# A change to a kernel

A Trainium2 kernel in Tile for eight cores. Each change is traced through the code before it is run; then its result is given, and at the end why.

## The inputs

From the reference program:

~~~python
D_MODEL = 2048
BATCH = 1
SEQ = 256
DEPTH = 1
SSD_WIDTH = D_MODEL
SSD_HEADDIM = 64
SSD_HEADS = SSD_WIDTH // SSD_HEADDIM
SSD_GROUPS = 4
SSD_STATE = 128
SSD_CONV_K = 3
SSD_CHUNK = 128
SC_WIDTH = D_MODEL
SC_GROUPS = 32
SC_CONV_K = 3
MIX_WIDTH = SSD_WIDTH + SC_WIDTH
XBC_WIDTH = SSD_WIDTH + 2 * SSD_GROUPS * SSD_STATE
IN_COLS = SSD_WIDTH + XBC_WIDTH + 2 * SSD_HEADS + 3 * SC_WIDTH
PEER_HEADS = 8
N_KEYS = 128
N_EXPERTS = N_KEYS * N_KEYS
PEER_TOPK = 16
D_QUERY = 512
PEER_TOKEN_BLOCK = 128
DEEPNORM_ALPHA = (2.0 * DEPTH) ** 0.25
DEEPNORM_BETA = (8.0 * DEPTH) ** -0.25
NORM_EPS = 1e-5
DT_MIN = 0.001
DT_MAX = 0.1
A_MIN = 1.0
A_MAX = 16.0
kernel_name = 'hymba_bissd_shortconv_peer_deepnorm_adaln'
_drawn_inputs = setup_float32
def setup_float32(seed: int = 0) -> dict:
    key = jax.random.key(0)
    ks = jax.random.split(key, 24)
    f32 = jnp.float32
    L = DEPTH
    def nrm(k, shape, std):
        return jax.random.normal(k, shape, f32) * std
    def dt_bias(k):
        dt = jnp.exp(jax.random.uniform(k, (L, SSD_HEADS), f32, math.log(DT_MIN), math.log(DT_MAX)))
        return dt + jnp.log(-jnp.expm1(-dt))
    return {
        'x': nrm(ks[0], (BATCH, SEQ, D_MODEL), 1.0),
        'c': nrm(ks[1], (BATCH, D_MODEL), 1.0),
        'w_ada': nrm(ks[2], (L, D_MODEL, 6 * D_MODEL), D_MODEL ** -0.5),
        'b_ada': nrm(ks[3], (L, 6 * D_MODEL), 0.01),
        'w_in': nrm(ks[4], (L, D_MODEL, IN_COLS), D_MODEL ** -0.5),
        'conv_ssd_w': nrm(ks[5], (L, SSD_CONV_K, XBC_WIDTH), SSD_CONV_K ** -0.5),
        'conv_ssd_b': nrm(ks[6], (L, XBC_WIDTH), 0.01),
        'dt_bias_f': dt_bias(ks[7]),
        'dt_bias_b': dt_bias(ks[8]),
        'a_log_f': jnp.log(jax.random.uniform(ks[9], (L, SSD_HEADS), f32, A_MIN, A_MAX)),
        'a_log_b': jnp.log(jax.random.uniform(ks[10], (L, SSD_HEADS), f32, A_MIN, A_MAX)),
        'd_skip': 1.0 + nrm(ks[11], (L, SSD_HEADS), 0.02),
        'ssd_norm_g': 1.0 + nrm(ks[12], (L, SSD_WIDTH), 0.02),
        'short_conv_w': nrm(ks[13], (L, SC_CONV_K, SC_WIDTH), SC_CONV_K ** -0.5),
        'sc_norm_g': 1.0 + nrm(ks[14], (L, SC_WIDTH), 0.02),
        'w_out': nrm(ks[15], (L, MIX_WIDTH, D_MODEL), DEEPNORM_BETA * MIX_WIDTH ** -0.5),
        'ln1_g': 1.0 + nrm(ks[16], (L, D_MODEL), 0.02),
        'ln1_b': nrm(ks[17], (L, D_MODEL), 0.01),
        'w_query': nrm(ks[18], (L, D_MODEL, PEER_HEADS * D_QUERY), D_MODEL ** -0.5),
        'sub_keys': nrm(ks[19], (L, PEER_HEADS, 2, N_KEYS, D_QUERY // 2), (D_QUERY // 2) ** -0.5),
        'expert_u': nrm(ks[20], (L, N_EXPERTS, D_MODEL), D_MODEL ** -0.5),
        'expert_v': nrm(ks[21], (L, N_EXPERTS, D_MODEL), DEEPNORM_BETA),
        'ln2_g': 1.0 + nrm(ks[22], (L, D_MODEL), 0.02),
        'ln2_b': nrm(ks[23], (L, D_MODEL), 0.01),
    }
def setup_float32(seed=0):
    import zlib
    import numpy as np
    out = dict(_drawn_inputs(seed))
    spreads = {}
    factors = {'conv_ssd_b': 6.164,
     'd_skip': 19.173,
     'ssd_norm_g': 3.68,
     'sc_norm_g': 3.991,
     'ln2_g': 7.794,
     'ln2_b': 16.216,
     'ln1_b': 2.725}
    for name, (base, spread) in spreads.items():
        noise = np.random.default_rng([zlib.crc32(name.encode()), seed]).standard_normal(out[name].shape)
        drawn = base * np.exp(spread * noise) if base else spread * noise
        out[name] = jnp.asarray(drawn.astype(out[name].dtype))
    for name, factor in factors.items():
        out[name] = (out[name] * factor).astype(out[name].dtype)
    return out
def setup_inputs():
    return {k: jnp.asarray(v).astype(jnp.bfloat16) for k, v in setup_float32(0).items()}
~~~

## The kernel

This version passes the check below. Parts that the changes do not touch are left out, as marked.

~~~python
import concourse.bass as bass
from concourse import mybir
from concourse.masks import make_identity
F32 = mybir.dt.float32
BF = mybir.dt.bfloat16
U32 = mybir.dt.uint32
ALU = mybir.AluOpType
ACT = mybir.ActivationFunctionType
AX = mybir.AxisListType
GROUPS = [list(range(8))]
NST = 7
ALPHA = 2.0 ** 0.25
# ... lines 13 to 24 left out
def _body(tc, ins, outs, dbg=None):
    nc = tc.nc
    V, S, G, T, SY = nc.vector, nc.scalar, nc.gpsimd, nc.tensor, nc.sync
    def dump(name, ap):
        if dbg and name in dbg:
            SY.dma_start(out=dbg[name][:], in_=ap)
    loads = []
    DEPTH = 3
    def after(i, j):
        tc.add_manual_dep(
            i.ins,
            j.ins.name,
            mybir.DependencyInfo(mybir.DependencyClass.Sync, mybir.DependencyReason.DATA),
            reason="bounded load queue",
        )
    def load(out, in_, gate=None):
# ... lines 41 to 47 left out
    def bc(ap, axis, shape):
        return ap.unsqueeze(axis).to_broadcast(shape)
    def gather(out_ap, in_ap, pattern, kind="repeat"):
        with tc.collective(replica_groups=GROUPS, shared_outs=[out_ap], sems=1) as cc:
            (recv,) = cc.sems
            inc = cc.remote_dma_broadcast_einops(out_ap, in_ap, remote_sem=recv, **{kind: pattern})
            cc.wait_inc(recv, inc, acquire=[out_ap])
    class Gathers:
        def __init__(self, *outs_):
            self.outs = outs_
        def __enter__(self):
            self.cm = tc.collective(replica_groups=GROUPS, shared_outs=list(self.outs), sems=len(self.outs))
            self.cc = self.cm.__enter__()
            self.incs = {}
            return self
        def send(self, n, in_ap, pattern, kind="repeat"):
            self.incs[n] = self.cc.remote_dma_broadcast_einops(self.outs[n], in_ap, remote_sem=self.cc.sems[n], **{kind: pattern})
        def __exit__(self, *exc):
            if exc[0] is None:
                for n in range(len(self.outs)):
                    self.cc.wait_inc(self.cc.sems[n], self.incs[n], acquire=[self.outs[n]])
            return self.cm.__exit__(*exc)
    from contextlib import ExitStack
    es = ExitStack()
    with es:
        pool = lambda n, b=1: es.enter_context(tc.sbuf_pool(name=n, bufs=b))
        cst = pool("cst")
# ... lines 75 to 77 left out
        ps = es.enter_context(tc.psum_pool(name="ps", bufs=1))
        eg = tc.sbuf_pool(name="early", bufs=2)
        tmp = eg.__enter__()
        def w8(name):
            return wp.tile([128, 16, 256], BF, name=name, tag="w8")
        def big(name, shape=(128, 8, 512)):
            return s8.tile(list(shape), BF, name=name, tag="s8")
        def mm(shape=(128, 512), dt=F32):
            return ps.tile(list(shape), dt, name="mm", tag="mm", bufs=4)
        def kload(t, src, gate=None):
            for h in range(2):
                g = gate[h] if isinstance(gate, tuple) else gate
                load(t[:, h * 8 : h * 8 + 8, :], src[h * 1024 : h * 1024 + 1024, :].rearrange("(k p) c -> p k c", p=128), g)
        def trp(shape, dt=BF):
            return ps.tile(list(shape), dt, name="tr", tag="tr", bufs=2)
        def sml(shape, dt=F32):
            return ps.tile(list(shape), dt, name="sm", tag="sm", bufs=2)
        crow = cst.tile([16, 128], BF, name="crow")
        SY.dma_start(out=crow[:], in_=ins["c"][0].rearrange("(k p) -> k p", p=128))
# ... lines 97 to 101 left out
        SY.dma_start(out=brow[:], in_=ins["b_ada"][0].rearrange("(m c) -> m c", m=6)[:, bass.ds(pid * 256, 256)])
        def ada(m, gate=None):
            t = w8(f"wa{m}")
            kload(t, ins["w_ada"][0][:, bass.ds(pid * 256 + m * 2048, 256)], gate)
            return t
        wa = {}
        for m in (1, 0):
            wa[m] = ada(m)
        load(x_sb[:, 1, :], ins["x"][0][128:256, :])
        idf = cst.tile([128, 128], F32, name="idf")
        make_identity(nc, idf[:])
        idb = cst.tile([128, 128], BF, name="idb")
        V.tensor_copy(idb[:], idf[:])
# ... lines 115 to 117 left out
        lrow = cst.tile([32, 256], BF, name="lrow")
        wdt = cst.tile([128, 16, 8], BF, name="wdt")
        cw, cb = ins["conv_ssd_w"][0], ins["conv_ssd_b"][0]
        own = bass.ds(pid * 256, 256)
        small = []
        def gl(out, in_):
            small.append(G.dma_start(out=out, in_=in_))
        for n, k in enumerate(("dt_bias_f", "dt_bias_b", "a_log_f", "a_log_b", "d_skip")):
            gl(rowt[:, 4 * n : 4 * n + 4], ins[k][:, bass.ds(pid * 4, 4)])
        SY.dma_start(out=vec[0:3, :], in_=cw[:, own])
        SY.dma_start(out=vec[3:4, :], in_=cb[own].unsqueeze(0))
        SY.dma_start(out=vec[9:12, 0:128], in_=cw[:, bass.ds(pid * 128 + 2048, 128)])
        SY.dma_start(out=vec[12:13, 0:128], in_=cb[bass.ds(pid * 128 + 2048, 128)].unsqueeze(0))
        SY.dma_start(out=vec[4:5, :], in_=ins["ssd_norm_g"][:, own])
        SY.dma_start(out=vec[5:8, :], in_=ins["short_conv_w"][0][:, own])
        SY.dma_start(out=vec[8:9, :], in_=ins["sc_norm_g"][:, own])
# ... lines 134 to 137 left out
        G.affine_select(out=mL, in_=mL, pattern=[[-1, 128]], compare_op=ALU.is_ge, fill=0.0, base=0, channel_multiplier=1)
        dm = cst.tile([128, 2, 128], BF, name="dm")
        V.tensor_scalar(dm[:], tri[:], -1.0, 1.0, ALU.mult, ALU.add)
        sel = cst.tile([24, 8], BF, name="sel")
        self_ = cst.tile([24, 8], F32, name="self_")
        V.tensor_tensor(self_[:], idf[0:24, 0:8], idf[0:24, 8:16], ALU.add)
        V.tensor_tensor(sel[:], self_[:], idf[0:24, 16:24], ALU.add)
        idbig = cst.tile([128, 128], BF, name="idbig")
        V.tensor_scalar(idbig[:], idf[:], 1.0e30, None, ALU.mult)
        onesb = cst.tile([128, 128], BF, name="onesb")
# ... lines 148 to 153 stand in the diff
        V.memset(blk[64:128, 64:128], 1.0)
        epsc = cst.tile([128, 3], F32, name="epsc")
        for n, e in enumerate((512 * EPS, 64 * EPS, EPS)):
            V.memset(epsc[:, n : n + 1], e)
        def rsqrt(out, in_, n):
            S.activation(out, in_, ACT.Ln, bias=epsc[:, n : n + 1])
            S.activation(out, out, ACT.Exp, scale=-0.5)
        E = mybir.EngineType
        es.enter_context(tc.manual_schedule(engines={E.PE, E.Activation, E.DVE}))
        pc = trp([128, 16])
        T.transpose(pc[:], crow[:], idb[0:16, 0:16])
# ... lines 165 to 168 left out
        S.activation(ce[:], ce[:], ACT.Exp, scale=-1.0)
        cd = cst.tile([128, 16], F32, name="cd")
        V.tensor_scalar(cd[:], ce[:], 1.0, None, ALU.add)
# ... lines 172 to 175 left out
        V.tensor_scalar(cn[:], cg[:], -1.0, 1.0, ALU.mult, ALU.add)
        V.tensor_tensor(ce[:], ce[:], cn[:], ALU.mult)
        V.tensor_tensor(ce[:], ce[:], cg[:], ALU.add)
# ... lines 179 to 182 left out
        V.tensor_tensor(sc2[:, :, 1], cs[:], sc2[:, :, 0], ALU.subtract)
        bT = cst.tile([128, 6, 2], F32, name="bT")
        pv = trp([128, 2, 6])
        for ct in range(2):
            T.transpose(pv[:, ct, :], brow[:, ct * 128 : ct * 128 + 128], idb[0:6, 0:6])
        V.tensor_copy(bT[:].rearrange("p m c -> p c m"), pv[:])
        def modcol(m, out):
            p = sml([128, 2, 2])
            for ct in range(2):
                for k in range(16):
                    T.matmul(p[:, ct, :], wa[m][:, k, ct * 128 : ct * 128 + 128], sc2[:, k, :], start=k == 0, stop=k == 15)
            t = cst.tile([128, 2], F32, name=f"modt{m}")
            V.tensor_reduce(t[:], p[:], AX.X, ALU.add)
            return V.scalar_tensor_tensor(out, t[:], 1.0 if m in (1, 4) else 0.0, bT[:, m, :], ALU.add, ALU.add)
        xT = big("xT", (128, 16, 256))
        def x_tr(t):
            for a8 in range(2):
                p = trp([128, 8, 128])
                for a in range(8):
                    T.transpose(p[:, a, :], x_sb[:, t, (a8 * 8 + a) * 128 : (a8 * 8 + a + 1) * 128], idb[:])
# ... lines 203 to 222 left out
        def win(name, pieces, gate=None):
# ... lines 224 to 233 left out
        for o, off in ((0, O_DT), (4, O_DT + 32)):
# ... lines 235 to 242 left out
        for a in range(16):
            R, ct = a // 2, a % 2
# ... lines 245 to 249 left out
        xown = cst.tile([128, 16, 32], F32, name="xown")
# ... lines 251 to 263 left out
        def proj(w, c0, n=128):
# ... lines 265 to 268 left out
        def silu(out, src, scale=1.0):
# ... lines 270 to 289 left out
        for ct in range(2):
# ... lines 291 to 323 left out
        wa[2] = ada(2)
        wo = []
        for half in range(2):
            t = w8(f"wo{half}")
            tv = t[:].rearrange("p a b -> p (a b)").rearrange("p (k d) -> p k d", k=4)
            for q in (1, 0):
                src = ins["w_out"][0][bass.ds(pid * 256 + q * 2048, 256), half * 1024 : half * 1024 + 1024]
# ... lines 331 to 393 left out
        pys = [ps.tile([128, 256], F32, name="py", tag="tr", bufs=2) for _ in range(2)]
# ... lines 395 to 412 left out
        def accum(h, d, mt):
            c, hh = h // 2, h % 2
            for k, (a, b, i, l) in enumerate(BLK[d]):
                T.matmul(
# ... lines 417 to 421 left out
                    skip_group_check=True,
# ... lines 423 to 426 left out
        for h in range(4):
            Ls = [decay(h, d) for d in range(2)]
            if h == 0:
                do_gc(0)
                pcb = mm((128, 2, 256))
                for i in range(2):
                    T.matmul(pcb[:, i, :], bcs[0][:, i * 128 : i * 128 + 128], bcs[1][:], start=True, stop=True)
                S.copy(cbm[:, 0, 0:256], pcb[:, 0, :])
                V.tensor_copy(cbm[:, 1, 128:384], pcb[:, 1, :])
                S.copy(cbm[:, 0, 256:384], pcb[:, 1, 128:256])
# ... lines 437 to 442 left out
            if h == 1:
                modcol(2, m3[:])
                gather(e3[:], m3[:], "R p f -> S p R f")
            if h % 2:
                c = h // 2
                yv = tmp.tile([128, 256], F32, name="yv")
                V.scalar_tensor_tensor(yv[:], xsf[:, c, :], dcol[:, c : c + 1], pys[c][:], ALU.mult, ALU.add)
                V.scalar_tensor_tensor(yg[:, c, :], yv[:], 0.5, sz[:, c, :], ALU.mult, ALU.mult)
                S.activation(ysq[:, c, :], yg[:, c, :], ACT.Square)
        S.preload_act_table_set("natural_log_exp_and_others")
        ev = lambda c: V.tensor_copy if c == "V" else S.copy
        ut, us_, utp = {}, {}, {}
        def u_load(ii, gate=None):
            us_[ii] = st.tile([128, 2048], BF, name="us", tag="st")
            load(us_[ii][:], ins["expert_u"][0][ii * 128 : ii * 128 + 128, :], gate)
        def u_trp(ii):
            utp[ii] = [trp([128, 8, 128]) for _ in range(2)]
            for hf in range(2):
                for a in range(8):
                    T.transpose(utp[ii][hf][:, a, :], us_[ii][:, (hf * 8 + a) * 128 : (hf * 8 + a + 1) * 128], idb[:])
        def u_ev(ii, engs):
            if ii % 2 == 0:
                ut[ii // 2] = wp.tile([128, 2, 16, 128], BF, name=f"ut{ii // 2}", tag="w8")
            for hf in range(2):
                ev(engs[hf])(ut[ii // 2][:, ii % 2, hf * 8 : hf * 8 + 8, :], utp[ii][hf][:])
        def u_tr(ii, engs):
            u_trp(ii)
            u_ev(ii, engs)
        def u_mm(ii):
            p = mm((128, 256))
            for a in range(16):
                T.matmul(p[:], ut[ii // 2][:, ii % 2, a, :], h2v(a), start=a == 0, stop=a == 15)
            S.activation(act[:, ii, :], p[:], ACT.Gelu)
        yn = tmp.tile([128, 4, 256], BF, name="yn", bufs=1)
        pss = sml([128, 2])
        for t in range(2):
            for c in range(2):
                T.matmul(pss[:, t : t + 1], ysq[:, c, t * 128 : t * 128 + 128], onesb[:, 0:1], start=c == 0, stop=c == 1)
        m2 = cst.tile([128, 2], F32, name="m2")
# ... lines 482 to 490 stand in the diff
        do_gb(1)
        kT = cst.tile([128, 4, 128], BF, name="kT")
        p = trp([128, 4, 128])
# ... lines 494 to 499 stand in the diff
        rsqrt(rs[:], ssp[:], 0)
        pq = mm((128, 512))
        for c in range(2):
            T.matmul(pq[:, c * 256 : c * 256 + 256], blk[:], sq[:, c, :], start=True, stop=True)
        rq = tmp.tile([128, 512], F32, name="rq", bufs=1)
        rsqrt(rq[:], pq[:], 1)
        u_trp(0)
        prs = mm((128, 256))
        for t in range(2):
            T.matmul(prs[:, t * 128 : t * 128 + 128], rs[:, t : t + 1].to_broadcast([128, 128]), idf[:], start=True, stop=True)
        for c in range(2):
# ... lines 511 to 664 stand in the diff
        rt = tmp.tile([16, 8, 3, 32], BF, name="rt", bufs=1)
        resbs = []
        ges = []
        def topk(tt):
            sc = scs[tt]
            tv = tmp.tile([128, 2, 16], F32, name="tv")
            ti = tmp.tile([128, 2, 16], U32, name="ti")
            for o in (0, 8):
                for j in range(2):
                    V.max(tv[:, j, o : o + 8], sc[:, j, :])
# ... lines 675 to 684 left out
            cand = tmp.tile([128, 16, 16], F32, name="cand")
            V.tensor_tensor(cand[:], bc(tv[:, 0, :], 2, [128, 16, 16]), bc(tv[:, 1, :], 1, [128, 16, 16]), ALU.add)
            yield
            cf = cand[:].rearrange("p a b -> p (a b)")
# ... lines 689 to 699 left out
            ges.append((sv, nm))
# ... lines 701 to 711 left out
            res = tmp.tile([128, 2, 16], F32, name="res")
            for j in range(2):
                V.tensor_tensor(eq[:, j], bc(abf[:, j, :], 1, [128, 16, 16]), io32[:, 0:16, 0:16], ALU.is_equal)
            yield
            V.tensor_tensor(eq[:], eq[:], bc(tif[:], 3, [128, 2, 16, 16]), ALU.mult)
            yield
            V.tensor_reduce(res[:], eq[:].rearrange("p j n k -> p j k n"), AX.X, ALU.add)
            resb = tmp.tile([128, 3, 16], BF, name="resb")
            resbs.append(resb)
# ... lines 721 to 739 stand in the diff
                ge = tmp.tile([128, 16], F32, name="ge")
# ... lines 741 to 759 stand in the diff
        def onehots(t8):
            o1 = tmp.tile([128, 128, 8], BF, name="o1")
            o2 = tmp.tile([128, 128, 8], BF, name="o2")
            row = lambda n: bc(rr[:, 32 * n + t8 * 8 : 32 * n + t8 * 8 + 8], 1, [128, 128, 8])
            i = V.tensor_tensor(o2[:], io32[:, :, 0:8], row(1), ALU.is_equal)
            V.tensor_tensor(o1[:], io32[:, :, 0:8], row(0), ALU.is_equal)
# ... lines 766 to 772 stand in the diff
            for t4 in range(2):
                t0 = t8 * 8 + t4 * 4
                p = mm((128, 4, 128))
                for n in range(4):
                    T.matmul(p[:, n, :], o2[:, :, t4 * 4 + n], o1[:, :, t4 * 4 + n], start=True, stop=True)
                S.copy(gs_[:, :, :, t0 : t0 + 4], p[:].rearrange("p n (s i) -> p s i n", s=8))
            if t8 == 3:
                gr = big("grecv", (128, 8, 16, 32))
# ... lines 781 to 794 stand in the diff
                        gate_g = i
                    nx += 1
        gated(15)
        dump("W", act[:])
# ... lines 799 to 890 stand in the diff
~~~

## The check

Each version is built for the chip and then run in the instruction-level simulator with its race detector on. The run must end, and the outputs must be finite and agree with the reference within bounds. A version can fail by a data race, a semaphore race, a deadlock, NaN or inf, wrong values, a read of memory that it has not written, or a refusal by the build. The simulator fills memory that was never written with NaN and refuses most reads of bytes that still belong to an earlier tile. Tile gives a tile its slot at its first write; tiles of one tag take their slots in the order in which the code first writes them, while other ready work may be reordered; a deadlock over slots is found when the kernel is built.

## Change 1, to the kernel above

~~~diff
--- before.py
+++ after.py
@@ -148,6 +148,8 @@
         V.memset(onesb[:], 1.0)
         onesm = cst.tile([128, 128], BF, name="onesm")
         V.memset(onesm[:], 1.0 / 2048)
+        onesn = cst.tile([128, 1], BF, name="onesn")
+        V.memset(onesn[:], -1.0 / 2048)
         blk = cst.tile([128, 128], BF, name="blk")
         V.memset(blk[:], 0.0)
         V.memset(blk[0:64, 0:64], 1.0)
@@ -482,9 +484,14 @@
         gate2 = V.tensor_copy(m2[:], pss[:])
         u_load(0)
         u_load(1)
-        wa[4] = ada(4, gate2)
-        wa[3] = ada(3)
-        for ii in range(2, 5):
+        wa[4] = ada(4)
+        wa[3] = ada(3, gate2)
+        wq = []
+        def wq_load(j, gate=None):
+            wq.append(w8(f"wq{j}"))
+            kload(wq[j], ins["w_query"][0][:, j * 256 : j * 256 + 256], gate)
+        wq_load(0)
+        for ii in range(2, 4):
             u_load(ii)
         e2 = cst.tile([128, 8, 2], F32, name="e2")
         gather(e2[:], m2[:], "R p f -> S p R f")
@@ -494,6 +501,11 @@
         for n in range(4):
             T.transpose(p[:, n, :], key[:, n // 2, (n % 2) * 128 : (n % 2) * 128 + 128], idb[:])
         V.tensor_copy(kT[:], p[:])
+        lT = cst.tile([128, 4, 16], F32, name="lT")
+        ln = lambda n: lT[:, n, :]
+        pl = trp([128, 2, 32])
+        for ct in range(2):
+            T.transpose(pl[:, ct, :], lrow[:, ct * 128 : ct * 128 + 128], idb[0:32, 0:32])
         ssp = cst.tile([128, 2], F32, name="ssp")
         V.tensor_reduce(ssp[:], e2[:, bass.ds(grp * 2, 2), :].rearrange("p r t -> p t r"), AX.X, ALU.add)
         rs = cst.tile([128, 2], F32, name="rs")
@@ -511,154 +523,138 @@
             V.scalar_tensor_tensor(yn[:, c, :], yg[:, c, :], gsc[:, 0, c : c + 1], prs[:], ALU.mult, ALU.mult)
         for c in range(2):
             V.scalar_tensor_tensor(yn[:, 2 + c, :], ysc[:, c, :], gsc[:, 1, c : c + 1], rq[:, c * 256 : c * 256 + 256], ALU.mult, ALU.mult)
+        for ct in range(2):
+            V.tensor_copy(lT[:].rearrange("p n (r c) -> p c (n r)", c=2)[:, ct], pl[:, ct, :])
+        ga = cst.tile([128, 32], F32, name="ga")
+        V.tensor_scalar(ga[:].rearrange("p (n a) -> p n a", n=2), lT[:, 0:2, :], ALPHA, None, ALU.mult)
         u_ev(0, "VS")
         dump("yn", yn[:])
         m4 = cst.tile([128, 2, 2], F32, name="m4")
         e4 = cst.tile([128, 8, 4], F32, name="e4")
-        sm_ = big("smix", (128, 2, 8, 8, 32))
+        sm_ = big("smix", (128, 2, 8, 16, 16))
         rm = big("rmix", (128, 2, 8, 256))
         wops = {}
-        def wo_mm(a, ks):
-            if a not in wops:
-                wops[a] = mm((128, 256))
+        def wo_mm(h, a, ks):
+            if (h, a) not in wops:
+                wops[h, a] = mm((128, 128))
             for k in ks:
-                T.matmul(wops[a][:], wo[a // 8][:, k, (a % 8) * 128 : (a % 8) * 128 + 128], yn[:, k, :], start=k == 0, stop=k == 3)
-        def wo_out(a):
-            p = wops[a]
+                y = yn[:, k, :].rearrange("p (s h t) -> p h s t", s=8, h=2)[:, h]
+                T.matmul(wops[h, a][:], wo[a // 8][:, k, (a % 8) * 128 : (a % 8) * 128 + 128], y, start=k == 0, stop=k == 3)
+        def wo_out(h, a):
             g1c = e3[:, a // 2, a % 2 : a % 2 + 1]
-            o = sm_[:, a // 8, :, a % 8, :]
-            pv_ = p[:].rearrange("p (s t) -> p s t", s=8)
+            o = sm_[:, h, :, a, :]
+            pv_ = wops[h, a][:].rearrange("p (s t) -> p s t", s=8)
             if a % 2:
                 return V.tensor_scalar(o, pv_, g1c, None, ALU.mult)
             return S.activation(o, pv_, ACT.Copy, scale=g1c)
+        modcol(4, m4[:, 0, :])
         for a in range(3):
-            wo_mm(a, (0, 1))
-        with Gathers(rm[:, 0], e4[:], rm[:, 1]) as gx:
+            wo_mm(0, a, (0, 1))
+        with Gathers(rm[:, 0], e4[:]) as gx:
             for a in range(16):
-                wo_mm(a, (2, 3) if a < 3 else (0, 1, 2, 3))
-                gate3 = wo_out(a)
+                wo_mm(0, a, (2, 3) if a < 3 else (0, 1, 2, 3))
+                gate_a = wo_out(0, a)
                 if a == 7:
-                    gx.send(0, sm_[:, 0].rearrange("p s a t -> p s (a t)"), "R p S f -> S p R f", "rearrange")
-                    u_load(5, gate3)
-                    for n, m in enumerate((4, 3)):
-                        modcol(m, m4[:, n, :])
+                    modcol(3, m4[:, 1, :])
                     gx.send(1, m4[:].rearrange("p a b -> p (a b)"), "R p f -> S p R f")
-            gx.send(2, sm_[:, 1].rearrange("p s a t -> p s (a t)"), "R p S f -> S p R f", "rearrange")
-        wq = []
-        for j in range(2):
-            wq.append(w8(f"wq{j}"))
-            kload(wq[j], ins["w_query"][0][:, j * 256 : j * 256 + 256], gate3)
-        u_load(6)
+            gx.send(0, sm_[:, 0].rearrange("p s a t -> p s (a t)"), "R p S f -> S p R f", "rearrange")
+        wq_load(1, gate_a)
         eg.__exit__(None, None, None)
         tmp = es.enter_context(tc.sbuf_pool(name="late", bufs=2, reuse_waits="tile"))
         io32 = tmp.tile([128, 128, 16], BF, name="io32", tag="io32", bufs=1)
         G.iota(io32[:], pattern=[[1, 128], [0, 16]], base=0, channel_multiplier=0, allow_small_or_imprecise_dtypes=True)
-        class Norm:
-            def __init__(self, name, res):
-                self.res = res
-                self.v = tmp.tile([128, 16, 32], F32, name=name + "v", tag="lnv", bufs=1)
-                self.vb = tmp.tile([128, 16, 64], BF, name=name + "vb", tag="lnvb", bufs=2)
-                self.p = sml([128, 64])
-                self.mu = tmp.tile([128, 32], F32, name=name + "mu", tag="lnmu", bufs=1)
-                self.r = tmp.tile([128, 32], F32, name=name + "r", tag="lnr", bufs=1)
-            def put(self, src, a0, a1):
-                s = slice(a0, a1)
-                V.tensor_tensor(self.v[:, s], self.res[:, s], src, ALU.add)
-                S.activation(self.vb[:, s, 32:64], self.v[:, s], ACT.Square)
-                V.tensor_copy(self.vb[:, s, 0:32], self.v[:, s])
-            def stat(self, chunks, first, last):
-                for a in chunks:
-                    T.matmul(self.p[:], onesm[:], self.vb[:, a, :], start=first, stop=last and a == chunks[-1])
-                    first = False
-            def add(self, src, a0, a1):
-                self.put(src, a0, a1)
-                self.stat(range(a0, a1), a0 == 0, a1 == 16)
-            def stats(self):
-                p, mu, r = self.p, self.mu, self.r
-                V.tensor_copy(mu[:], p[:, 0:32])
-                V.tensor_tensor(r[:], mu[:], mu[:], ALU.mult)
-                V.tensor_tensor(r[:], p[:, 32:64], r[:], ALU.subtract)
-                rsqrt(r[:], r[:], 2)
-                return mu, r
-            def done(self):
-                v = self.v
-                mu, r = self.stats()
-                V.tensor_tensor(v[:], v[:], bc(mu[:], 1, [128, 16, 32]), ALU.subtract)
-                V.tensor_tensor(v[:], v[:], bc(r[:], 1, [128, 16, 32]), ALU.mult)
-                return v
-        act = big("act", (128, 16, 256))
-        lT = cst.tile([128, 4, 16], F32, name="lT")
-        ln = lambda n: lT[:, n, :]
         v16 = lambda ap: ap.rearrange("p (r c) -> p r c", c=2)
         mod4 = lambda n: e4[:, :, 2 * n : 2 * n + 2]
         g2_ = cst.tile([128, 16], F32, name="g2_")
         b2_ = cst.tile([128, 16], F32, name="b2_")
-        ga = cst.tile([128, 32], F32, name="ga")
-        pl = trp([128, 2, 32])
-        for ct in range(2):
-            T.transpose(pl[:, ct, :], lrow[:, ct * 128 : ct * 128 + 128], idb[0:32, 0:32])
-        for ct in range(2):
-            V.tensor_copy(lT[:].rearrange("p n (r c) -> p c (n r)", c=2)[:, ct], pl[:, ct, :])
-        V.tensor_scalar(ga[:].rearrange("p (n a) -> p n a", n=2), lT[:, 0:2, :], ALPHA, None, ALU.mult)
-        n1 = Norm("l1", xown[:])
-        for half in range(2):
-            psum8 = mm((128, 256))
+        act = big("act", (128, 16, 256))
+        v1 = tmp.tile([128, 2, 16, 16], F32, name="l1v", tag="lnv", bufs=1)
+        vb1 = tmp.tile([128, 2, 16, 32], BF, name="l1vb", tag="lnvb", bufs=2)
+        mr1 = tmp.tile([128, 2, 2, 16], F32, name="l1mr", bufs=1)
+        hm = tmp.tile([128, 2, 16, 16], BF, name="hm", bufs=1)
+        h2 = big("h2", (128, 16, 256))
+        h2h = lambda h: h2[:, 8 * h : 8 * h + 8, :]
+        h2v = lambda a: h2[:, :, a * 16 : a * 16 + 16]
+        B16 = [128, 16, 16]
+        psums, pst1 = {}, {}
+        def ln1_sum(h):
+            psums[h] = mm((128, 256))
             for R in range(8):
-                T.matmul(psum8[:], idb[:], rm[:, half, R, :], start=R == 0, stop=R == 7)
-            n1.add(psum8[:].rearrange("p (a t) -> p a t", a=8), half * 8, half * 8 + 8)
-            if half == 0:
-                u_tr(1, "VS")
-        V.tensor_tensor(v16(g2_[:]), v16(ln(0)), mod4(0), ALU.mult)
-        V.tensor_tensor(v16(b2_[:]), v16(ln(1)), mod4(0), ALU.mult)
-        V.tensor_tensor(v16(b2_[:]), v16(b2_[:]), mod4(1), ALU.add)
-        mu, r = n1.stats()
-        u_tr(2, "SS")
+                T.matmul(psums[h][:], idb[:], rm[:, h, R, :], start=R == 0, stop=R == 7)
+        def ln1_put(h):
+            V.tensor_tensor(v1[:, h], xown[:, :, h * 16 : h * 16 + 16], psums[h][:].rearrange("p (a t) -> p a t", a=16), ALU.add)
+            S.activation(vb1[:, h, :, 16:32], v1[:, h], ACT.Square)
+            V.tensor_copy(vb1[:, h, :, 0:16], v1[:, h])
+        def ln1_stat(h):
+            pst1[h] = sml([128, 32])
+            for a in range(16):
+                T.matmul(pst1[h][:], onesm[:], vb1[:, h, a, :], start=a == 0, stop=a == 15)
+        def ln1_out(h):
+            p, mu, r = pst1[h], mr1[:, h, 0, :], mr1[:, h, 1, :]
+            V.tensor_copy(mu, p[:, 0:16])
+            V.tensor_tensor(r, mu, mu, ALU.mult)
+            V.tensor_tensor(r, p[:, 16:32], r, ALU.subtract)
+            rsqrt(r, r, 2)
+            ht = tmp.tile(B16, F32, name="ht", tag="cand")
+            V.tensor_tensor(v1[:, h], v1[:, h], bc(mu, 1, B16), ALU.subtract)
+            V.tensor_tensor(ht[:], v1[:, h], bc(g2_[:], 2, B16), ALU.mult)
+            V.tensor_tensor(ht[:], ht[:], bc(r, 1, B16), ALU.mult)
+            i = V.tensor_tensor(hm[:, h], ht[:], bc(b2_[:], 2, B16), ALU.add)
+            gather(h2h(h), hm[:, h].rearrange("p a t -> p (a t)"), "R p f -> S p R f")
+            return i
+        for a in range(16):
+            wo_mm(1, a, (0, 1, 2, 3))
+            gate_b = wo_out(1, a)
+            if a == 11:
+                ln1_sum(0)
+            if a == 13:
+                ln1_put(0)
+                V.tensor_tensor(v16(g2_[:]), v16(ln(0)), mod4(0), ALU.mult)
+                V.tensor_tensor(v16(b2_[:]), v16(ln(1)), mod4(0), ALU.mult)
+                V.tensor_tensor(v16(b2_[:]), v16(b2_[:]), mod4(1), ALU.add)
+        gather(rm[:, 1], sm_[:, 1].rearrange("p s a t -> p s (a t)"), "R p S f -> S p R f", "rearrange")
+        u_load(4, gate_b)
+        ln1_stat(0)
+        u_tr(1, "SS")
+        gate_h = ln1_out(0)
+        u_load(5, gate_h)
+        u_load(6)
+        u_trp(2)
+        ln1_sum(1)
+        ln1_put(1)
+        u_ev(2, "SS")
+        ln1_stat(1)
         u_tr(3, "SS")
-        hm = tmp.tile([128, 16, 32], BF, name="hm", tag="hm", bufs=1)
-        ht = tmp.tile([128, 512], F32, name="ht", tag="scT", bufs=1)[:].rearrange("p (a t) -> p a t", a=16)
-        h2 = big("h2")
-        h2h = h2[:].rearrange("p r f -> p (r f)").rearrange("p (h r f) -> p h r f", h=2, r=8)
-        h2v = lambda a: h2h[:, a // 8, :, (a % 8) * 32 : (a % 8) * 32 + 32]
-        nv = n1.v[:]
-        V.tensor_tensor(nv, nv, bc(mu[:], 1, [128, 16, 32]), ALU.subtract)
-        with Gathers(h2h[:, 0], h2h[:, 1]) as gx:
-            for half in range(2):
-                s = slice(half * 8, half * 8 + 8)
-                V.tensor_tensor(nv[:, s], nv[:, s], bc(r[:], 1, [128, 8, 32]), ALU.mult)
-                V.tensor_tensor(ht[:, s], nv[:, s], bc(g2_[:, s], 2, [128, 8, 32]), ALU.mult)
-                gate4 = V.tensor_tensor(hm[:, s], ht[:, s], bc(b2_[:, s], 2, [128, 8, 32]), ALU.add)
-                gx.send(half, hm[:, s].rearrange("p a t -> p (a t)"), "R p f -> S p R f")
-        dump("hm", hm[:])
-        for ii in range(4, NST):
-            u_tr(ii, "SV")
+        gate4 = ln1_out(1)
         for ii in range(NST, 2 * NST):
             u_load(ii, gate4 if ii == NST else None)
-        x1a = tmp.tile([128, 16, 32], F32, name="x1a", bufs=1)
-        V.tensor_tensor(x1a[:], nv, bc(ga[:, 0:16], 2, [128, 16, 32]), ALU.mult)
-        V.tensor_tensor(x1a[:], x1a[:], bc(ga[:, 16:32], 2, [128, 16, 32]), ALU.add)
+        x1a = tmp.tile([128, 2, 16, 16], F32, name="x1a", bufs=1)
+        def residual():
+            for h in range(2):
+                V.tensor_tensor(x1a[:, h], v1[:, h], bc(mr1[:, h, 1, :], 1, B16), ALU.mult)
+                V.tensor_tensor(x1a[:, h], x1a[:, h], bc(ga[:, 0:16], 2, B16), ALU.mult)
+                V.tensor_tensor(x1a[:, h], x1a[:, h], bc(ga[:, 16:32], 2, B16), ALU.add)
         qh = tmp.tile([128, 4, 256], BF, name="qh", bufs=1)
         ql = tmp.tile([128, 4, 256], BF, name="ql", bufs=1)
         scT = tmp.tile([128, 512], F32, name="scT", tag="scT", bufs=1)[:].rearrange("p (j t) -> p j t", j=2)
-        def score(j):
-            p = mm((128, 256))
+        scs = []
+        cols = lambda h: slice(h * 128, h * 128 + 128)
+        def query(h, i):
+            p = mm((128, 128))
+            for a in range(16):
+                T.matmul(p[:], wq[i // 2][:, a, (i % 2) * 128 : (i % 2) * 128 + 128], h2h(h)[:, :, a * 16 : a * 16 + 16], start=a == 0, stop=a == 15)
+            S.copy(qh[:, i, cols(h)], p[:])
+            V.tensor_tensor(ql[:, i, cols(h)], p[:], qh[:, i, cols(h)], ALU.subtract)
+        def score(h, j):
+            p = mm((128, 128))
             for n in range(4):
                 i = 2 * j + n % 2
-                T.matmul(p[:], kT[:, i, :], (ql if n // 2 else qh)[:, i, :], start=n == 0, stop=n == 3)
-            (V.tensor_copy if j else S.copy)(scT[:, j, :], p[:])
-        for i in range(4):
-            p = mm((128, 256))
-            for a in range(16):
-                T.matmul(p[:], wq[i // 2][:, a, (i % 2) * 128 : (i % 2) * 128 + 128], h2v(a), start=a == 0, stop=a == 15)
-            S.copy(qh[:, i, :], p[:])
-            V.tensor_tensor(ql[:, i, :], p[:], qh[:, i, :], ALU.subtract)
-            if i == 2:
-                score(0)
-        score(1)
-        scs = []
-        for tt in range(2):
+                T.matmul(p[:], kT[:, i, :], (ql if n // 2 else qh)[:, i, cols(h)], start=n == 0, stop=n == 3)
+            S.copy(scT[:, j, cols(h)], p[:])
+        def scores(h):
             p = mm((128, 256))
             for j in range(2):
-                T.transpose(p[:, j * 128 : j * 128 + 128], scT[:, j, tt : 256 : 2], idf[:])
+                T.transpose(p[:, j * 128 : j * 128 + 128], scT[:, j, cols(h)], idf[:])
             sc = tmp.tile([128, 2, 128], F32, name="sc")
             S.copy(sc[:], p[:].rearrange("p (j k) -> p j k", j=2))
             scs.append(sc)
@@ -721,19 +717,41 @@
             yield
             V.tensor_copy(resb[:, 0:2, :], res[:])
             yield
-        for _ in zip(topk(0), topk(1)):
-            pass
+        def adv(g, n):
+            for _ in range(n):
+                next(g, None)
+        for i in range(4):
+            query(0, i)
+            if i == 2:
+                score(0, 0)
+        u_tr(4, "SS")
+        score(0, 1)
+        scores(0)
+        tk0 = topk(0)
+        u_tr(5, "SS")
+        for i in range(4):
+            query(1, i)
+            if i == 2:
+                score(1, 0)
+            adv(tk0, 2)
+        u_tr(6, "SS")
+        score(1, 1)
+        scores(1)
+        adv(tk0, 4)
+        tk1 = topk(1)
+        for _ in range(20):
+            adv(tk0, 1)
+            adv(tk1, 1)
         def unit(n, between=None):
             k = n + NST
             if k < 16:
-                u_tr(k, "SS" if k < 11 else "VS")
+                u_tr(k, "SS" if k < 10 else "VS")
                 if k + NST < 16:
                     u_load(k + NST)
             if between:
                 between()
             u_mm(n)
-        for ii in range(3):
-            unit(ii)
+        unit(0)
         def weights():
             for tt in range(2):
                 sv, nm = ges[tt]
@@ -741,19 +759,19 @@
                 S.activation(ge[:], sv[:], ACT.Exp, bias=nm[:, 0:1], accum_out=nm[:, 1:2])
                 V.reciprocal(nm[:, 1:2], nm[:, 1:2])
                 V.tensor_scalar(resbs[tt][:, 2, :], ge[:], nm[:, 1:2], None, ALU.mult)
-        unit(3, weights)
-        unit(4)
+        unit(1, weights)
+        unit(2)
         for tt in range(2):
             p = sml([16, 3, 128], BF)
             for n in range(3):
                 T.transpose(p[:, n, :], resbs[tt][:, n, :], idb[:])
-            V.tensor_copy(rt[:, :, :, tt : 32 : 2], p[:].rearrange("k n (s q) -> k n s q", s=8).rearrange("k n s q -> k s n q"))
+            V.tensor_copy(rt[:, :, :, tt * 16 : tt * 16 + 16], p[:].rearrange("k n (s q) -> k s n q", s=8))
         rr = tmp.tile([128, 96], BF, name="rr", bufs=1)
         gather(rr[:], rt[:].rearrange("k s n t -> k s (n t)"), "R k S f -> S (R k) f", "rearrange")
         wa[5] = ada(5)
         m5 = cst.tile([128, 2], F32, name="m5")
         e5 = cst.tile([128, 8, 2], F32, name="e5")
-        unit(5, lambda: modcol(5, m5[:]))
+        unit(3, lambda: modcol(5, m5[:]))
         gather(e5[:], m5[:], "R p f -> S p R f")
         gs_ = big("gsend", (128, 8, 16, 32))
         os_ = {}
@@ -766,7 +784,7 @@
             V.tensor_tensor(o1[:], o1[:], row(2), ALU.mult)
             os_[t8] = o1, o2
             return i
-        unit(6)
+        unit(4)
         gate_v = onehots(0)
         for t8 in range(4):
             o1, o2 = os_[t8]
@@ -781,14 +799,15 @@
                 gather(gr[:].rearrange("p r i t -> p r (i t)"), gs_[:].rearrange("p s i t -> p s (i t)"), "R p S f -> S p R f", "rearrange")
             else:
                 onehots(t8 + 1)
-            unit(7 + t8)
+            unit(5 + t8)
+        residual()
         def gated(ii):
-            o = act[:, ii, :].rearrange("p (r t) -> p r t", r=8)
-            return V.tensor_tensor(o, o, gr[:, :, ii, :], ALU.mult)
+            o = act[:, ii, :].rearrange("p (h r t) -> p h r t", h=2, r=8)
+            return V.tensor_tensor(o, o, gr[:, :, ii, :].rearrange("p r (h t) -> p h r t", h=2), ALU.mult)
         nx = 0
-        for ii in range(11, 16):
+        for ii in range(9, 16):
             unit(ii)
-            if ii >= 13:
+            if ii >= 12:
                 while nx < ii:
                     i = gated(nx)
                     if nx == 0:
@@ -799,92 +818,144 @@
         S.preload_act_table_set("natural_log_exp_and_others")
         fs = big("fs", (128, 4, 1024))
         fr = big("fr", (128, 4, 1024))
-        gbB = tmp.tile([128, 2, 512], BF, name="gbB", tag="io32", bufs=1)
+        gbB = tmp.tile([128, 2, 256], BF, name="gbB", tag="io32", bufs=1)
         gB, bB = gbB[:, 0], gbB[:, 1]
-        v2 = tmp.tile([128, 16, 32], F32, name="l2v", tag="lnv", bufs=1)
-        vbs = {}
-        vg = tmp.tile([128, 512], F32, name="vg", tag="scT", bufs=1)[:].rearrange("p (b a t) -> p b a t", b=4, a=4)
-        blocks = (0, 2, 4, 6, 1, 3, 5, 7)
-        pieces = ((0, 1), (2, 3), (4, 5), (6,), (7,))
-        view = lambda b, n: b[:, n // 2].rearrange("p (s f) -> p s f", s=8) if n < 6 else b[:, 3, (n - 6) * 512 : (n - 5) * 512].rearrange("p (s f) -> p s f", s=8)
-        pmu, pms = sml([128, 1]), sml([128, 1])
-        def collect(q):
-            blks = pieces[q]
-            w = 64 * len(blks)
-            p9 = mm((128, w))
-            for R in range(8):
-                T.matmul(p9[:], idb[:], view(fr, blks[0])[:, R, :], start=R == 0, stop=R == 7)
-            vb = vbs[q] = tmp.tile([128, 2, 2, 2, 4, 32], BF, name="l2vb", tag="lnvb", bufs=2)
-            for k, n in enumerate(blks):
-                v = blocks[n]
-                s = slice(2 * v, 2 * v + 2)
-                rp = bc(v2[:, s], 2, [128, 2, 4, 32])
-                V.tensor_tensor(v2[:, s], x1a[:, s], p9[:, k * 64 : k * 64 + 64].rearrange("p (a t) -> p a t", a=2), ALU.add)
-                S.activation(vb[:, k, 1], rp, ACT.Square)
-                V.tensor_copy(vb[:, k, 0], rp)
-            for n in blks:
-                v = blocks[n]
-                V.tensor_tensor(vg[:, 2 * (v % 2) : 2 * (v % 2) + 2, v // 2, :], v2[:, 2 * v : 2 * v + 2], bc(ln(2)[:, 2 * v : 2 * v + 2], 2, [128, 2, 32]), ALU.mult)
-        def collect_stat(q):
-            for k, n in enumerate(pieces[q]):
-                for o, pp in ((0, pmu), (1, pms)):
-                    for x in range(2):
-                        T.matmul(pp[:], vbs[q][:, k, o, x].rearrange("p a t -> p (a t)"), onesm[:, 0:1], start=n == 0 and x == 0, stop=n == 7 and x == 1)
-        pT = trp([128, 4, 128], F32)
-        def turn(b):
-            T.transpose(pT[:, b, :], vg[:, b].rearrange("p a t -> p (a t)"), idf[:])
-        for n, vch in enumerate(blocks):
-            vt = w8(f"vt{vch}")
-            kload(vt, ins["expert_v"][0][:, vch * 256 : vch * 256 + 256], {0: gate_v, 4: gate_g}.get(n))
-            if n == 6:
-                for t, k in ((gB, "ln2_g"), (bB, "ln2_b")):
-                    for a in range(4):
-                        SY.dma_start(out=t[a * 32 : a * 32 + 32, :], in_=ins[k][:, a * 512 : a * 512 + 512].to_broadcast([32, 512]))
+        v2 = tmp.tile([128, 2, 16, 16], F32, name="l2v", tag="lnv", bufs=1)
+        vg = tmp.tile([128, 512], F32, name="vg", tag="scT", bufs=1)[:].rearrange("p (h b a t) -> p h b a t", h=2, b=2, a=8)
+        vt = {}
+        for n in range(8):
+            vt[n] = w8(f"vt{n}")
+            kload(vt[n], ins["expert_v"][0][:, n * 256 : n * 256 + 256], {0: gate_v, 4: gate_g}.get(n))
+        for t, k in ((gB, "ln2_g"), (bB, "ln2_b")):
+            for a in range(8):
+                SY.dma_start(out=t[a * 16 : a * 16 + 16, :], in_=ins[k][:, a * 256 : a * 256 + 256].to_broadcast([16, 256]))
+        class Piece:
+            def __init__(self, tile, off, blks, hs):
+                self.blks, self.hs = blks, hs
+                self.X, self.H = 2 * len(blks), len(hs)
+                w = self.H * self.X * 16
+                self.w = w
+                self.src = fs[:, tile, off : off + 8 * w].rearrange("p (s f) -> p s f", s=8)
+                self.dst = fr[:, tile, off : off + 8 * w].rearrange("p (s f) -> p s f", s=8)
+                self.vb = {}
+            def put(self, n, dd, p):
+                x = 2 * self.blks.index(n) + dd
+                o = self.src.rearrange("p s (h x t) -> p s h x t", h=self.H, t=16)[:, :, :, x, :]
+                if self.H == 1:
+                    o = o[:, :, 0, :]
+                    i = p[:].rearrange("p (s t) -> p s t", s=8)
+                else:
+                    o = o.rearrange("p s h t -> p h s t")
+                    i = p[:].rearrange("p (h s t) -> p h s t", h=2, s=8)
+                a = 2 * n + dd
+                gc_ = e5[:, a // 2, a % 2 : a % 2 + 1]
+                if dd:
+                    V.tensor_scalar(o, i, gc_, None, ALU.mult)
+                else:
+                    S.activation(o, i, ACT.Copy, scale=gc_)
+            def collect(self):
+                X, H, h0, a0, v0 = self.X, self.H, self.hs[0], 2 * self.blks[0], self.blks[0]
+                p9 = mm((128, self.w))
+                for R in range(8):
+                    T.matmul(p9[:], idb[:], self.dst[:, R, :], start=R == 0, stop=R == 7)
+                V.tensor_tensor(v2[:, h0 : h0 + H, a0 : a0 + X, :], x1a[:, h0 : h0 + H, a0 : a0 + X, :], p9[:].rearrange("p (h x t) -> p h x t", h=H, x=X), ALU.add)
+                for h in self.hs:
+                    vb = self.vb[h] = tmp.tile([128, X, 2, 8, 16], BF, name="l2vb", tag="lnvb", bufs=2)
+                    v = v2[:, h, a0 : a0 + X, :]
+                    rp = bc(v, 2, [128, X, 8, 16])
+                    S.activation(vb[:, :, 1], rp, ACT.Square)
+                    V.tensor_copy(vb[:, :, 0], rp)
+                for h in self.hs:
+                    v = v2[:, h, a0 : a0 + X, :].rearrange("p (a b) t -> p a b t", b=2)
+                    g = ln(2)[:, a0 : a0 + X].rearrange("p (a b) -> p a b", b=2).unsqueeze(3).to_broadcast([128, X // 2, 2, 16])
+                    V.tensor_tensor(vg[:, h, :, v0 : v0 + X // 2, :].rearrange("p b a t -> p a b t"), v, g, ALU.mult)
+            def stat(self):
+                for h in self.hs:
+                    for x in range(self.X):
+                        for k in range(2):
+                            T.matmul(
+                                pst[:, 2 * h + k : 2 * h + k + 1],
+                                self.vb[h][:, x, k].rearrange("p a t -> p (a t)"),
+                                onesm[:, 0:1] if k else onesn[:],
+                                start=self.blks[0] == 0 and h == 0 and x == 0 and k == 0,
+                                stop=self.blks[-1] == 7 and x == self.X - 1,
+                                skip_group_check=True,
+                            )
+        pst = sml([128, 4])
+        pa0, pa1 = Piece(0, 0, (0, 1), (0, 1)), Piece(1, 0, (2, 3), (0, 1))
+        pb0, pb1 = Piece(2, 0, (4, 5), (0,)), Piece(2, 512, (6, 7), (0,))
+        pc0, pc1, pc2 = Piece(3, 0, (4, 5), (1,)), Piece(3, 512, (6,), (1,)), Piece(3, 768, (7,), (1,))
+        def vblock(n, piece):
             for dd in range(2):
-                a = vch * 2 + dd
-                p = mm((128, 256))
+                p = mm((128, 128 * piece.H))
+                c0 = 128 * piece.hs[0]
                 for ii in range(16):
-                    T.matmul(p[:], vt[:, ii, dd * 128 : dd * 128 + 128], act[:, ii, :], start=ii == 0, stop=ii == 15)
-                gc_ = e5[:, a // 2, a % 2 : a % 2 + 1]
-                x = ((n % 2) * 2 if n < 6 else 0) + dd
-                o = view(fs, n)[:, :, x * 32 : x * 32 + 32]
-                pv_ = p[:].rearrange("p (s t) -> p s t", s=8)
-                if a % 2:
-                    V.tensor_scalar(o, pv_, gc_, None, ALU.mult)
-                else:
-                    S.activation(o, pv_, ACT.Copy, scale=gc_)
-            if n % 2 == 1 or n == 6:
-                gather(view(fr, n), view(fs, n), "R p S f -> S p R f", "rearrange")
-            for at, q in ((3, 0), (5, 1), (6, 2), (7, 3)):
-                if n == at:
-                    collect(q)
-            for at, q in ((4, 0), (6, 1), (7, 2)):
-                if n == at:
-                    collect_stat(q)
-        collect_stat(3)
-        for b in range(2):
-            turn(b)
-        collect(4)
-        collect_stat(4)
-        for b in range(2, 4):
-            turn(b)
-        mr = tmp.tile([128, 4], F32, name="mr", bufs=1)
-        mu, r, nmr = mr[:, 0:1], mr[:, 1:2], mr[:, 2:3]
-        V.tensor_copy(mu, pmu[:])
-        V.tensor_tensor(r, mu, mu, ALU.mult)
-        V.tensor_tensor(r, pms[:], r, ALU.subtract)
-        rsqrt(r, r, 2)
-        V.scalar_tensor_tensor(nmr, mu, -1.0, r, ALU.mult, ALU.mult)
-        oa = big("oall")
-        ov = outs[0][0].rearrange("(r t) (a f) -> a t r f", r=8, a=4)
-        om = tmp.tile([128, 512], BF, name="om", bufs=1)
-        ub = tmp.tile([128, 512], F32, name="ub", tag="cand", bufs=2)
-        with Gathers(*[oa[:, :, hb * 256 : hb * 256 + 256] for hb in range(2)]) as gx:
-            for hb in range(2):
-                s = slice(hb * 256, hb * 256 + 256)
-                V.scalar_tensor_tensor(ub[:, s], gB[:, s], nmr, bB[:, s], ALU.mult, ALU.add)
-                V.scalar_tensor_tensor(om[:, s], pT[:, 2 * hb : 2 * hb + 2, :].rearrange("p b d -> p (b d)"), r, ub[:, s], ALU.mult, ALU.add)
-                gx.send(hb, om[:, s], "R p f -> S p R f")
-        for hb in range(2):
-            for a in range(4):
-                (SY if a % 2 else S).dma_start(out=ov[a][:, :, hb * 256 : hb * 256 + 256], in_=oa[a * 32 : a * 32 + 32, :, hb * 256 : hb * 256 + 256])
+                    T.matmul(p[:], vt[n][:, ii, dd * 128 : dd * 128 + 128], act[:, ii, c0 : c0 + 128 * piece.H], start=ii == 0, stop=ii == 15)
+                piece.put(n, dd, p)
+        def send(piece):
+            gather(piece.dst, piece.src, "R p S f -> S p R f", "rearrange")
+        oa = big("oall", (128, 2, 8, 256))
+        ov = outs[0][0].rearrange("(r h t) (a f) -> h a t r f", r=8, h=2, a=8)
+        om = tmp.tile([128, 2, 256], BF, name="om", bufs=1)
+        pTs = {}
+        def turn(h):
+            pTs[h] = trp([128, 2, 128], F32)
+            for b in range(2):
+                T.transpose(pTs[h][:, b, :], vg[:, h, b].rearrange("p a t -> p (a t)"), idf[:])
+        def ln2_out(h):
+            mr = tmp.tile([128, 4], F32, name="mr")
+            r = mr[:, 2:3]
+            V.tensor_copy(mr[:, 0:2], pst[:, 2 * h : 2 * h + 2])
+            V.scalar_tensor_tensor(r, mr[:, 0:1], mr[:, 0:1], mr[:, 1:2], ALU.mult, ALU.subtract)
+            S.activation(r, r, ACT.Ln, bias=epsc[:, 2:3], scale=-1.0)
+            S.activation(r, r, ACT.Exp, scale=-0.5)
+            tb = tmp.tile([128, 256], F32, name="tb", tag="cand")
+            V.scalar_tensor_tensor(tb[:], gB, mr[:, 0:1], pTs[h][:].rearrange("p b d -> p (b d)"), ALU.mult, ALU.add)
+            V.scalar_tensor_tensor(om[:, h], tb[:], r, bB, ALU.mult, ALU.add)
+        def store(h, engines, gate=None):
+            for a in range(8):
+                i = engines[a % len(engines)].dma_start(out=ov[h][a], in_=oa[a * 16 : a * 16 + 16, h])
+                if gate is not None:
+                    after(i, gate)
+        vblock(0, pa0)
+        vblock(1, pa0)
+        send(pa0)
+        vblock(2, pa1)
+        pa0.collect()
+        vblock(3, pa1)
+        send(pa1)
+        pa0.stat()
+        vblock(4, pb0)
+        pa1.collect()
+        vblock(5, pb0)
+        send(pb0)
+        pa1.stat()
+        vblock(6, pb1)
+        vblock(7, pb1)
+        send(pb1)
+        pb0.collect()
+        vblock(4, pc0)
+        pb0.stat()
+        pb1.collect()
+        vblock(5, pc0)
+        pb1.stat()
+        turn(0)
+        with Gathers(pc0.dst, oa[:, 0], pc1.dst) as gx:
+            gx.send(0, pc0.src, "R p S f -> S p R f", "rearrange")
+            ln2_out(0)
+            gx.send(1, om[:, 0], "R p f -> S p R f")
+            vblock(6, pc1)
+            gx.send(2, pc1.src, "R p S f -> S p R f", "rearrange")
+        vblock(7, pc2)
+        send(pc2)
+        pc0.collect()
+        pc0.stat()
+        pc1.collect()
+        pc1.stat()
+        pc2.collect()
+        pc2.stat()
+        turn(1)
+        store(0, [SY])
+        ln2_out(1)
+        gather(oa[:, 1], om[:, 1], "R p f -> S p R f")
+        store(1, [SY, S])
~~~

### Trace

1. Hunks in order.
 - Constants: `onesn` [128,1] BF, memset to -1/2048.
 - Loads: `gate2` moves from `wa[4]` to `wa[3]`; `wq_load(0)` moves forward (tag `w8`); `u_load` covers 2 and 3 only.
 - `kT` region: `lT` in `cst`, and `pl = trp([128, 2, 32])` with its two transposes, move up to just after the `kT` copy (PSUM tag `tr`).
 - After `yn`: the copies `pl` to `lT`, and `ga`.
 - Output projection: split into token halves, `mm` tiles of 128 columns, `sm_`/`rm` halved by token; two gathers in `Gathers`, a third alone.
 - LN1: class `Norm` removed; `v1`, `vb1`, `mr1`, `hm`, `ht`, `h2` and per-half functions.
 - Query, scores and top-k: per half, interleaved by `adv`. `unit` numbers shift; `rt` and `gated` get new token views.
 - Tail: class `Piece`, `pst` [128,4], `pTs`, `ln2_out`, `store`.

2. `onesn`. It is [128,1] BF, written by `V.memset(onesn[:], -1.0 / 2048)` ahead of every use, and first read in `Piece.stat` as a matmul operand in SBUF. Legal, and written first.

3. Loads. The `w8` first writes now run `wa4, wa3, wq0, ut0, wq1, ut1`. The `w8` pool's `bufs` is left out, so its slot pressure cannot be totalled. `wq` is defined before its first use, and `gate2` still precedes `ada(3, gate2)`. Nothing here shows a fault.

4. The moved `pl`: tag `tr` has `bufs=2`. Each tile is at most one bank (`[128, 8, 128]` BF is 2 KiB), and the PSUM pool holds 4 `mm`, 2 `tr` and 2 `sm`, which is all 8 banks. First writes of `tr` from the `kT` lines on:
 - `p = trp([128, 4, 128])`: slot A. Written by four transposes, read by `V.tensor_copy(kT[:], p[:])`.
 - `pl = trp([128, 2, 32])`: slot B. Written by two transposes; its readers are the two `V.tensor_copy(lT[:]...[:, ct], pl[:, ct, :])`.
 - `u_trp(0)`: `utp[0] = [trp([128, 8, 128]) for _ in range(2)]`, two more tiles.
 The naming of A and B is arbitrary; what counts is two live tiles and then two more.

5. Can `u_trp(0)` get both slots? For `hf = 0` the transposes write the first tile, which takes slot A once the `kT` copy has run. For `hf = 1, a = 0` the second tile needs a further slot. Slot A now holds `utp[0][0]`, whose reader is `u_ev(0, "VS")`, placed after the `yn` lines and the `lT` copies. Slot B holds `pl`. So the `hf = 1` transposes wait for one of those readers, and the earlier of them is the pair of `lT` copies on VectorE.

6. When can the `lT` copies run? They stand after the `yn` loops:
 - `V.scalar_tensor_tensor(yn[:, c, :], yg[:, c, :], gsc[:, 0, c : c + 1], prs[:], ALU.mult, ALU.mult)` for c = 0, 1;
 - the two `ysc` operations with `rq`;
 - then `for ct in range(2): V.tensor_copy(lT..., pl[:, ct, :])`.
 The first `yn` operation reads `prs`. `prs` is written by `T.matmul(prs[:, t * 128 : t * 128 + 128], rs[:, t : t + 1].to_broadcast([128, 128]), idf[:], start=True, stop=True)`, which stands after `u_trp(0)` on TensorE.

7. Could the engines' order break the circle? The body enters `tc.manual_schedule(engines={E.PE, E.Activation, E.DVE})` before any of these lines, and by its name and arguments TensorE and VectorE keep the written order. The Trainium skill's PSUM page says the VectorE queue is strict FIFO and that matmuls start and complete in program order; the only reordering in TensorE is LDWEIGHTS being pulled ahead, which frees no slot. The chain is then:
 - TensorE: `u_trp(0)`, `hf = 1`, waits for `pl` to be released;
 - `pl` is released after the `lT` copies;
 - VectorE: the `lT` copies queue behind `yn[:, 0, :]`;
 - `yn[:, 0, :]` waits for the `prs` matmuls;
 - TensorE: the `prs` matmuls queue behind `u_trp(0)`.
 This closes on itself.

8. Does a hidden line intervene? The lines from `do_gb(1)` to the `yn` loops are all printed or in the diff. `do_gb`'s body is left out, but its call stands before `p = trp(...)` and cannot release `pl`. The `pys` tiles, also tag `tr`, were last read at `h == 3`, so they do not add a third slot. In the old code `pl` was allocated after `u_ev(0, "VS")`, and its copies followed its transposes directly with no `trp` between, so no such circle existed. The cycle stands on printed lines.

9. Projection halves, `mm` with 4 slots. Three partial groups (a = 0..2) leave one slot free for a = 3, and `wo_mm(0, 0, (2, 3))` completes before `wo_out(0, 0)`. In the second half `psums[0]` is held from a = 11 to a = 13 beside `wops[1, 12]` and `wops[1, 13]`: no shortage. The `y` slice `(s h t)` with t = 16 gives 8·16 = 128 columns, matching the `mm` tile.

10. LN1. `pst1[h]` is `sml` with 32 columns: 0 to 15 the means, 16 to 31 the squares, matching `vb1`. `ln1_put(0)` at a = 13 writes `vb1` before `ln1_stat(0)`. `g2_` and `b2_` are written before `ln1_out(0)`. `u_trp(2)` takes both `tr` slots, and only `mm` and VectorE/ScalarE work lies before `u_ev(2, "SS")`, so that pattern is free of the fault in step 7.

11. Top-k and weights. `scores(h)` transposes columns `h*128` to `h*128+127`, so partitions run as (rank, 16 tokens). `rt[:, :, :, tt * 16 : tt * 16 + 16]` from `(s q)`, s = 8, q = 16, agrees, as does `gated` with `(h r t)`.

12. Tail. In `pst`, only the first matmul (`blks[0] == 0`, h = 0, x = 0, k = 0) sets `start`. The other three columns find their bits clear and overwrite, which is the idiom the Trainium skill's PSUM page allows for disjoint columns. `mr[:, 0]` is -mean; `r` becomes mean² - E[x²], and Ln with scale -1 gives ln(var + eps). `lnvb` with `bufs=2`: `pa0.collect` takes two, and `pa0.stat` precedes `pa1.collect`, so that order closes.

13. Weighing. The only fault found is the circle of steps 5 to 7, met well before any output and independent of timing, given written order on TensorE and VectorE. It is a wait for a slot, which the build finds as a deadlock. The remaining regions show nothing ahead of it. Forecast: deadlock, at `u_trp(0)` waiting for `pl`'s slot.

Verdict before the run: it deadlocks (chance of passing: 6 in 100).

### Result

The version deadlocked.

~~~text
concourse.bass_interp.DeadlockException: Deadlock detected!
Tile tr_959 (needed by I-968, InstMatmult from kernel.py::464) is waiting for a slot of tag 'tr' (without tag= or offset=, a tile's tag is its name) of pool 'ps' (bufs=2); all of that tag's slots are held by tr_944, tr_958.
If the tiles on a line above must be live at the same time, raise bufs= for their tag or give some of them another tag.
Core 0, ins I-969, InstMatmult from kernel.py::464 deadlocked waiting for instruction I-968, InstMatmult from kernel.py::464 to start in instruction I-969
Core 0, ins I-970, InstMatmult from kernel.py::464 deadlocked waiting for instruction I-969, InstMatmult from kernel.py::464 to start in instruction I-970
Core 0, ins I-972, InstMatmult from kernel.py::464 deadlocked waiting for instruction I-970, InstMatmult from kernels/tile_own_e
~~~

## Trying a fix

Steps 5 to 7 found this: tr_959 is likely utp[0][1], wanted by I-968, while tr_944 (pl) and tr_958 (utp[0][0]) hold both slots. The message is cut after I-970. pl's copies must precede any VectorE work that needs prs, so they move beside its transposes.

~~~diff
--- before.py
+++ after.py
@@ -507,4 +507,6 @@
         for ct in range(2):
             T.transpose(pl[:, ct, :], lrow[:, ct * 128 : ct * 128 + 128], idb[0:32, 0:32])
+        for ct in range(2):
+            V.tensor_copy(lT[:].rearrange("p n (r c) -> p c (n r)", c=2)[:, ct], pl[:, ct, :])
         ssp = cst.tile([128, 2], F32, name="ssp")
         V.tensor_reduce(ssp[:], e2[:, bass.ds(grp * 2, 2), :].rearrange("p r t -> p t r"), AX.X, ALU.add)
@@ -524,6 +526,4 @@
         for c in range(2):
             V.scalar_tensor_tensor(yn[:, 2 + c, :], ysc[:, c, :], gsc[:, 1, c : c + 1], rq[:, c * 256 : c * 256 + 256], ALU.mult, ALU.mult)
-        for ct in range(2):
-            V.tensor_copy(lT[:].rearrange("p n (r c) -> p c (n r)", c=2)[:, ct], pl[:, ct, :])
         ga = cst.tile([128, 32], F32, name="ga")
         V.tensor_scalar(ga[:].rearrange("p (n a) -> p n a", n=2), lT[:, 0:2, :], ALPHA, None, ALU.mult)
~~~

The two copies now wait only for the pl transposes and for earlier VectorE work, so both tr slots come free before u_trp(0) needs them, without prs. No tile or byte is added, and ga still reads lT after its writes. The remaining risk is a second fault behind the deadlock: the s8 and w8 slot counts and the number of yields in topk rest on left-out lines. The printed tail orders close, so passing is likelier than not. Chance of passing: 76 in 100.

The patched version passed the check.

The patched version passed, so the check found no second fault behind the deadlock; it was not run on a chip. The patch cures the fault: both `lT` copies now come before `u_trp(0)` asks for its slots. It keeps the early transposes of `pl` and gives up only the late place of the copies, since `ssp` on VectorE now follows them. Another place to mend is the tag: `pl` as a BF tile from `sml` would leave `tr` alone.

## Why change 1 failed

The rule is Tile's: a tile's slot comes free only after every access to that tile, so a tile written early and read late holds one of the tag's `bufs` throughout. The late reads must not depend on work that queues behind a tile waiting for that slot. Before the change, `pl` was first written after `u_ev(0, "VS")`, and its copies followed its transposes with no further `tr` tile between.

On a chip. The build stops while the instructions are being ordered, so no program exists and nothing reaches a chip.

The trace in hindsight. Steps 4 to 7 decided it, and they hold: two `tr` slots, `pl` keeping one until the `lT` copies, and those copies behind a `yn` operation that needs `prs`, whose matmuls stand behind `u_trp(0)` on TensorE.

Step 3 left the `w8` slots untotalled, because that pool's depth is left out. Step 7 read the kept order from the name and arguments of `manual_schedule`; the deadlock bears that out. Step 8 set aside the hidden body of `do_gb` by the place of its call. Steps 9 to 12 found no fault in the other regions, and the patched version passes with those lines unchanged.

To carry over. When a change moves a tile's first write earlier and leaves its reads late, list every tile of the same tag first written between them, compare with `bufs`, and check whether the late reads depend on work queued behind the first write of a tile that must wait.
